# A change to a kernel

A Trainium2 kernel in raw Bass. Each change is traced through the code before it is run; then its result is given, and at the end why.

## The inputs

From the reference program:

~~~python
D_MODEL = 1024
BATCH = 1
SEQ = 512
DEPTH = 4
N_MIXERS = 3
N_A_LAYERS = (DEPTH + 2) // 3
N_B_LAYERS = (DEPTH + 1) // 3
N_C_LAYERS = DEPTH // 3
NORM_EPS = 1e-6
NEG_BIG = -1e30
LB_FLOOR = 1e-30
A_WIDTH = D_MODEL
A_HEAD_DIM = 128
A_HEADS = A_WIDTH // A_HEAD_DIM
A_CHUNK = 64
B_HEAD_DIM = 64
B_HEADS = D_MODEL // B_HEAD_DIM
B_WIDTH = B_HEADS * B_HEAD_DIM
DILATED_GROUPS = ((128, 1), (512, 4), (2048, 16))
B_N_GROUPS = len(DILATED_GROUPS)
ALIBI_MAX_EXP = 8.0
C_WIDTH = D_MODEL
C_CHUNK = 128
C_GROUPS = 8
C_GROUP_DIM = C_WIDTH // C_GROUPS
kernel_name = 'hybrid_hgrn2_dilated_gmlp'
_drawn_inputs = setup_inputs
def setup_inputs(seed: int = 0) -> dict:
    key = jax.random.key(seed)
    ks = jax.random.split(key, 16)
    nrm = jax.random.normal
    f32 = jnp.float32
    return {
        'x': nrm(ks[0], (BATCH, SEQ, D_MODEL), f32),
        'norm_w': 1.0 + 0.02 * nrm(ks[1], (DEPTH, D_MODEL), f32),
        'a_w_in': nrm(ks[2], (N_A_LAYERS, D_MODEL, 4 * A_WIDTH), f32) * D_MODEL ** -0.5,
        'a_lower_bounds': 0.1 * nrm(ks[3], (N_A_LAYERS, A_WIDTH), f32),
        'a_o_norm_w': 1.0 + 0.02 * nrm(ks[4], (N_A_LAYERS, A_HEAD_DIM), f32),
        'a_w_out': nrm(ks[5], (N_A_LAYERS, A_WIDTH, D_MODEL), f32) * A_WIDTH ** -0.5,
        'b_w_in': nrm(ks[6], (N_B_LAYERS, D_MODEL, (3 * B_N_GROUPS + 1) * B_WIDTH), f32) * D_MODEL ** -0.5,
        'b_q_norm_w': 1.0 + 0.02 * nrm(ks[7], (N_B_LAYERS, B_N_GROUPS, B_HEAD_DIM), f32),
        'b_k_norm_w': 1.0 + 0.02 * nrm(ks[8], (N_B_LAYERS, B_N_GROUPS, B_HEAD_DIM), f32),
        'b_w_out': nrm(ks[9], (N_B_LAYERS, B_WIDTH, D_MODEL), f32) * B_WIDTH ** -0.5,
        'c_w_in': nrm(ks[10], (N_C_LAYERS, D_MODEL, 3 * C_WIDTH), f32) * D_MODEL ** -0.5,
        'c_v_norm_w': 1.0 + 0.02 * nrm(ks[11], (N_C_LAYERS, C_WIDTH), f32),
        'c_v_norm_b': 0.02 * nrm(ks[12], (N_C_LAYERS, C_WIDTH), f32),
        'c_w_s': nrm(ks[13], (N_C_LAYERS, C_GROUPS, C_CHUNK, C_CHUNK), f32) * C_CHUNK ** -0.5,
        'c_b_s': 1.0 + 0.1 * nrm(ks[14], (N_C_LAYERS, C_GROUPS, C_CHUNK), f32),
        'c_w_out': nrm(ks[15], (N_C_LAYERS, C_WIDTH, D_MODEL), f32) * C_WIDTH ** -0.5,
    }
def setup_inputs(seed=0):
    import zlib
    import numpy as np
    out = dict(_drawn_inputs(seed))
    spreads = {}
    factors = {'a_lower_bounds': 8.0,
     'a_o_norm_w': 3.845,
     'b_q_norm_w': 8.0,
     'b_k_norm_w': 8.0,
     'c_v_norm_w': 8.0,
     'c_v_norm_b': 8.0}
    for name, (base, spread) in spreads.items():
        noise = np.random.default_rng([zlib.crc32(name.encode()), seed]).standard_normal(out[name].shape)
        drawn = base * np.exp(spread * noise) if base else spread * noise
        out[name] = __import__('jax').numpy.asarray(drawn.astype(out[name].dtype))
    for name, factor in factors.items():
        out[name] = (out[name] * factor).astype(out[name].dtype)
    return out
~~~

## The kernel

This version passes the check below. Parts that the changes do not touch are left out, as marked.

~~~python
from contextlib import ExitStack
import numpy as np
import concourse.bass as bass
from concourse import mybir
F32 = mybir.dt.float32
F32R = mybir.dt.float32r
U8 = mybir.dt.uint8
ALU = mybir.AluOpType
ACT = mybir.ActivationFunctionType
AX = mybir.AxisListType.X
P = 128
D = 1024
# ... lines 13 to 15 left out
HEADS = D // P
# ... lines 17 to 98 left out
    before = np.where(j >= i, j - i - P, MASKED)
# ... lines 100 to 108 left out
def build(nc, x, norm_w, a_w_in, a_lower_bounds, a_o_norm_w, a_w_out, b_w_in, b_q_norm_w, b_k_norm_w,
# ... lines 110 to 116 left out
    with ctx:
# ... lines 118 to 167 left out
        a_kt = a_q2[:, 1, 0:3 * P].rearrange("p (t c) -> p t c", t=3)
# ... lines 169 to 210 left out
        ps = [ctx.enter_context(nc.psum_tensor(f"ps{n}", [P, S], F32)) for n in (0, 1)]
        scores2 = ctx.enter_context(nc.psum_tensor("scores2", [P, 2 * S], F32))
        ps += [scores2[:, 0:S], scores2[:, S:2 * S]]
        ps += [ctx.enter_context(nc.psum_tensor(f"ps{n}", [P, S], F32)) for n in range(4, 8)]
# ... lines 215 to 218 left out
        spare = ps[7]
        slot_banks = (score, (obank, spare), score, turn)
# ... lines 221 to 271 left out
        kT_ready = sem("kT_ready")
        kT_done = sem("kT_done")
        kv_ready = sem("kv_ready")
# ... lines 275 to 365 left out
        def h_banks(n, t):
            if t == 1:
                return score
            if t == 2:
                return (obank, spare)
# ... lines 371 to 392 left out
        def wide_bank(n, t):
            return acc[t] if t < 2 else ((obank, spare) if n == 2 else score)[t - 2]
# ... lines 395 to 397 left out
        def _(sp):
# ... lines 399 to 414 left out
            def load_layer(n, w, parts):
                per = len(parts)
                def body(j, par, proj, mix, end):
                    if proj:
# ... lines 419 to 460 left out
        def _(pool):
# ... lines 462 to 472 left out
            def layer_a(idx):
                H0 = HEADS * idx
                def body(j, par, proj, mix, end):
# ... lines 476 to 499 left out
                    if proj:
# ... lines 501 to 503 left out
                        if head:
                            pool.wait_ge(kT_ready, head)
# ... lines 506 to 515 left out
        def _(pe):
# ... lines 517 to 552 left out
            def spread_norm():
                for half in range(2):
                    nc.tensor.matmul((obank, spare)[half][:], ones_row, norm_row[:, half * S:(half + 1) * S],
# ... lines 556 to 594 left out
            def lead_in(n):
# ... lines 596 to 613 left out
                if n == 0:
                    pe.wait_ge(h_lo, 6)
                    pe.wait_ge(s_const, 16 * SMALL_CONSTANTS)
                    nc.tensor.transpose(spare[:, 0:40], vec_rows[:], ident[0:40, 0:40]).then_inc(s_vecT, 1)
# ... lines 618 to 642 left out
            def layer_a(n, idx):
                H0 = HEADS * idx
                def body(j, par, proj, mix, end):
# ... lines 646 to 648 left out
                    later = not static(h) or h > H0
                    def turn_v():
                        pe.wait_ge(v_act, h + 1)
                        if later:
# ... lines 653 to 657 left out
                    def own_and_pairs():
                        pe.wait_ge(qk_done, h + 1)
                        if later:
# ... lines 661 to 668 left out
                    def quad_scores(r):
# ... lines 670 to 672 left out
                        if r == 0 and later:
# ... lines 674 to 699 left out
                    def turn_k():
                        pe.wait_ge(keys_moved, h * LEVELS + LEVELS)
                        if later:
                            pe.wait_ge(kT_done, h)
                        for t in range(TT - 1):
                            last = nc.tensor.transpose(spare[:, t * P:(t + 1) * P],
                                                       k_level(2, prev)[:, t * P:(t + 1) * P], ident[:])
                        last.then_inc(kT_ready, 1)
                    def states():
                        pe.wait_ge(kT_done, h + 1)
                        pe.wait_ge(vT_done, h + 1)
                        pe.wait_ge(sd_done, h * KEPT + KEPT)
                        for t in range(TT - 1):
                            last = nc.tensor.matmul(score[0][:, t * P:(t + 1) * P], a_kt[:, t], a_vt[:, t],
                                                    start=True, stop=True)
                        last.then_inc(kv_ready, 1)
                    def values():
                        pe.wait_ge(sd_spread, h * SPREAD + SPREAD)
                        pe.wait_ge(st_step, h * 3 + 3)
                        if later:
# ... lines 720 to 727 left out
                    def turn_o():
# ... lines 729 to 735 left out
                        first = static(i) and i == 0
                        if c == 0 and not first:
                            pe.wait_ge(v_act, i + H0)
                        if c == 1 and not first:
                            pe.wait_ge(gate_done, i + H0)
                        if c == 2:
                            pe.wait_ge(f_act, i + (H0 + 1))
                        if c == 3:
                            pe.wait_ge(q_done, i + (H0 + 1))
                    last_proj = static(i) and i == HEADS - 1
                    def gate_bank(*ks):
                        for k in ks:
                            if k == 0:
                                pe.wait_ge(lo_done, chunk(IN0[n], len(A_PARTS), HEADS // 2 - 1, 1, 3) + 1)
                                pe.wait_ge(q_done, H0 + HEADS)
                            last = feature_step(acc[1][:], a_last_ring(1, 3), k)
                            if k < KT - 1:
                                last.then_inc(h_free, 1)
                            else:
                                last.then_inc(acc_ready, 1)
                    def first_tile(*ks):
                        for k in ks:
                            if k == 0:
                                pe.wait_ge(v_act, h + 1)
                            wide(n, k, (0,))
                    def third_tile(*ks):
                        for k in ks:
                            wide(n, k, (2,))
                    def last_tile(*ks):
                        for k in ks:
                            if k == 0:
                                pe.wait_ge(sd_spread, h * SPREAD + SPREAD)
                            wide(n, k, (3,))
                    def second_tile(*ks):
                        for k in ks:
                            if k == 0:
                                pe.wait_ge(gate_done, h + 1)
                            wide(n, k, (1,))
                    def second_half(*ks):
                        for k in ks:
                            wide(n, k, (2, 3))
                    def scores():
                        own_and_pairs()
                        for r in range(len(QUADS)):
                            quad_scores(r)
                    if mix and not proj:
                        turn_v()
                        gate_bank(3, 4, 5, 6, 7)
                        scores()
                        first_tile(0, 1)
                        second_tile(0, 1)
                        first_tile(2)
                        second_tile(2)
                        first_tile(3)
                        second_tile(3)
                        first_tile(4)
                        second_tile(4)
                        first_tile(5)
                        turn_k()
                        second_tile(5)
                        turn_o()
                        states()
                        last_tile(0, 1, 2)
                        values()
                        third_tile(0, 1, 2)
                        first_tile(6)
                        second_tile(6)
                        second_half(3, 4)
# ... lines 804 to 820 stand in the diff
                        c, k = divmod(ks, KT)
                        if proj and static(i) and i == 0 and c < 2:
                            last = feature_step(acc[c][:, 256:S], a_ring(par, c), k, slice(256, S))
                            if k == KT - 1:
                                last.then_inc(acc_ready, 1)
                        elif proj and not (last_proj and c == 3):
                            if k == 0:
                                pe.wait_ge(lo_done, chunk(IN0[n], len(A_PARTS), j, par, c) + 1)
                                bank_free(c)
                            last = feature_step(acc[c % 2][:], a_ring(par, c), k)
                            if k == KT - 1:
                                last.then_inc(acc_ready, 1)
                        for step in steps.get(ks, ()):
                            step()
                iterations(body)
            def layer_b(n):
                def body(j, par, proj, mix, end):
                    i = j * 2 + par
                    h = i - 1
                    prev = 1 - par
                    later = not static(h) or h > 0
                    def turn_qk(b, h=h, later=later):
                        g, part = divmod(b, 2)
                        if b < 6:
                            pe.wait_ge(qn_done, h * 3 + (g + 1))
                        else:
                            pe.wait_ge(vf_done, h + 1)
                        if b >= 2:
                            pe.wait_ge(qkT_done, h * B_TURNS + (b - 1))
                        elif later:
                            pe.wait_ge((w_copied, w_diff)[b], h)
                        for t in range(TT):
                            of = b_raw[:, g * 4 + t, part * P:(part + 1) * P] if b < 6 else b_vf[:, t * P:(t + 1) * P]
                            last = nc.tensor.transpose(turn[b % 2][:, t * P:(t + 1) * P], of, ident[:])
                        last.then_inc(qkT_ready, 1)
                    def scores(w):
                        stream = w // 2
                        if w % 2 == 0:
                            pe.wait_ge(qkT_done, h * B_TURNS + (6 if stream else 2))
                        if w == 0 and later:
                            pe.wait_ge(s_biased, h * B_SLOTS - 1)
                        if w == 1 and later:
                            pe.wait_ge(mg_sub, h)
                            pe.wait_ge(t_copied, h)
                        if w == 2:
                            pe.wait_ge(s_biased, h * B_SLOTS + 1)
                        if w == 3:
                            pe.wait_ge(pT_act, h * B_SLOTS + 2)
                            pe.wait_ge(pT_dve, h * B_SLOTS + 2)
                        for k in range(2):
                            u = 2 * w + k
                            t = u % TT
                            tile = slice(t * P, (t + 1) * P)
                            for g in (1, 2) if stream else (0,):
                                for e in range(2):
                                    head = slice(e * 64, e * 64 + 64)
                                    if stream:
                                        to, keys = slice((g - 1) * P, g * P), tile
                                    else:
                                        to, keys = slice(keys_from(u), 2 * P), slice(max(t - 1, 0) * P, (t + 1) * P)
                                    last = nc.tensor.matmul(slot_half(slot_banks[w][e], k)[:, to], b_qk[head, 2 * g, tile],
                                                            b_qk[head, 2 * g + 1, keys], start=True, stop=True)
                                    if k == 1 and g != 1:
                                        last.then_inc(s_ready, 1)
                    def turn_p(w):
                        pe.wait_ge(p_done, h * B_SLOTS + (w + 1))
                        if w == 2:
# ... lines 888 to 897 left out
                    def values(w):
# ... lines 899 to 904 left out
                        for at in range(keys_from(w), 4 * P, P):
# ... lines 906 to 908 left out
                            for e in range(2):
                                head = slice(e * 64, e * 64 + 64)
                                last = nc.tensor.matmul((obank, spare)[stream][head, t * P:(t + 1) * P], v[:, head],
# ... lines 912 to 943 left out
                    if mix and not proj:
# ... lines 945 to 958 left out
                        values(0)
                        scores(3)
                        values(1)
# ... lines 962 to 969 left out
                        values(2)
                        values(3)
                        second_half(4, 5, 6)
                        return
                    steps = {}
                    if mix:
                        for b in range(B_TURNS):
                            steps.setdefault(QK_TURNS[b], []).append(lambda b=b: turn_qk(b))
                        for w in range(B_SLOTS):
                            steps.setdefault(SCORES_AT[w // 2], []).append(lambda w=w: scores(w))
                        for w in range(B_SLOTS):
                            steps.setdefault(VALUES_AT[w // 2], []).append(lambda w=w: values(w))
                            steps.setdefault(TURN_AT[w], []).append(lambda w=w: turn_p(w))
                        steps[57] = [turn_lse]
                    if static(i) and i == HEADS - 1:
                        steps[74] = [lambda: turn_qk(0, i, True)]
                        steps[77] = [lambda: turn_qk(1, i, True)]
# ... lines 987 to 991 left out
                    for ks in range(begin, B_BANKS * KT):
                        v, k = divmod(ks, KT)
                        if proj:
# ... lines 995 to 1015 left out
                        for step in steps.get(ks, ()):
# ... lines 1017 to 1078 left out
        def _(act):
            def split_hi(slot, landed_at, ring, n):
                act.wait_ge(raw_landed[slot], landed_at)
                nc.scalar.activation(w_hi[:, ring], raw[:, slot], ACT.Copy).then_inc(hi_done, 1)
# ... lines 1083 to 1109 left out
            def first_norm():
                square(0, 0)
                square(0, 1)
                h_hi_parts(0, 0)
                split_first(0, (0,))
                h_hi_parts(0, 1)
                for half in range(2):
                    if half == 0:
                        act.wait_ge(nrow_spread, 2)
                    nc.scalar.activation(norm_b[:, half * S:(half + 1) * S], (obank, spare)[half][:],
                                         ACT.Copy).then_inc(nrow_copied, 1)
                square(0, 2)
                split_first(0, (1,))
                square(0, 3)
                h_hi_parts(0, 2)
                h_hi_parts(0, 3)
            def norm(n):
                if n == 0:
                    first_norm()
                    return
                for t in range(TT):
                    square(n, t)
                    if n == 1 and t == 3:
                        split_first(1, (3,))
                    if t:
                        h_hi_parts(n, t - 1)
                    if n == 1 and t == 2:
                        act.wait_ge(out_ready, OUT_UNITS - 1)
                        split_first(1, (2,))
                    if n == 1 and t == 3:
                        set_hi(0)
                h_hi_parts(n, TT - 1)
                if n == 1:
                    set_hi(1)
            def set_hi(t):
                if t == 0:
                    act.wait_ge(out_ready, OUT_UNITS)
                act.wait_ge(h_hi, 8 + 2 * t + 2)
                nc.scalar.activation(spread(op_hi, t), gathered(e_hi, t), ACT.Copy).then_inc(op_hi_set, 1)
            def h_hi_part(n, t, half):
                act.wait_ge(xT_done, 8 * n + 2 * t + half + 1)
                nc.scalar.activation(h_part(hi_bufs, n, t, half), turned_part(n, t, half),
                                     ACT.Copy).then_inc(h_hi, 1)
            def h_hi_parts(n, t):
                for half in range(2):
                    h_hi_part(n, t, half)
            def split_y(n, k):
                act.wait_ge(y_done, KT * n + k + 1)
                nc.scalar.activation(op_hi[:, k], y[:, k], ACT.Copy).then_inc(y_hi, 1)
            def output_chunks(n):
                split_out(n, (7,))
                if n + 1 < layers:
                    act.wait_ge(out_ready, OUT_UNITS * n + WIDE)
                    split_first(n + 1, (0, 1, 2, 3) if n == 1 else (0, 1))
            def layer_a(n, idx):
                H0, A0, per = HEADS * idx, ACC0[n], len(A_PARTS)
                def body(j, par, proj, mix, end):
                    i = j * 2 + par
                    h = i + (H0 - 1)
                    later = not static(h) or h > H0
                    def gate_sigmoid():
                        act.wait_ge(acc_ready, i * 4 + A0)
                        if not static(h) or h > 0:
                            act.wait_ge(gate_done, h)
                        nc.scalar.activation(a_sig[:, 1], acc[1][:], ACT.Sigmoid).then_inc(g_act, 1)
                    def freed_y(*ks):
                        for k in ks:
                            act.wait_ge(h_free, (KT - 1) * (2 * idx) + k + 1)
# ... lines 1178 to 1189 stand in the diff
                            act.wait_ge(rs_done, of)
                        nc.scalar.activation(a_ss[:, 1], a_ss[:, 0], ACT.Sqrt, scale=1.0 / P,
                                             bias=eps[:]).then_inc(oroot_done, 1)
                    def spread_windows():
                        act.wait_ge(sd_done, h * KEPT + KEPT)
                        for w in range(WINDOWS):
                            of = slice(w * WINDOW, (w + 1) * WINDOW)
                            last = nc.scalar.activation(a_sd[of, :, of], a_sw[of], ACT.Copy)
                        last.then_inc(sd_spread, 1)
                    def keep_blocks():
                        act.wait_ge(g_ready, h * G_STEPS + G_STEPS)
                        act.wait_ge(sd_done, h * KEPT + 5)
                        if later:
                            act.wait_ge(o_ready, h)
                        for group, tiles, w, at in ((0, slice(0, 2), 0, 0), (1, slice(2, 4), 0, 0), (2, slice(0, 3), 1, 0),
                                                    (3, slice(3, 4), 1, 0), (3, slice(0, 4), 2, 64)):
                            wide, count = (3 - w) * WINDOW, tiles.stop - tiles.start
                            at += QUAD_AT[-1][1]
                            of = score[1][group * WINDOW:(group + 1) * WINDOW, at:at + count * wide]
                            last = nc.scalar.activation(a_sd[w * WINDOW:(w + 1) * WINDOW, tiles, (w + 1) * WINDOW:],
                                                        of.rearrange("p (t c) -> p t c", t=count), ACT.Copy)
# ... lines 1211 to 1216 stand in the diff
                        root(h - 1)
                        keep_blocks()
                        split_out(n, (4,))
                        spread_windows()
                    if proj:
                        if static(i) and i == 0:
                            if n:
                                act.wait_ge(out_ready, OUT_UNITS * n)
                        else:
                            act.wait_ge(acc_ready, i * 4 + A0)
                        ring = a_last_ring if static(i) and i == HEADS - 1 else a_ring
                        split_chunks(IN0[n], per, j, par, (2, 3), ring)
                        act.wait_ge(acc_ready, i * 4 + (A0 + 1))
                        if not (static(i) and i < 2):
                            act.wait_ge(g_ready, i * G_STEPS + G_STEPS * (H0 - 1))
                        if not (static(i) and i + H0 == 0):
                            act.wait_ge(kf_done, i + H0)
                        nc.scalar.activation(a_t[:, par, 0:S], acc[0][:], ACT.Sigmoid)
                        nc.scalar.activation(a_sig[:, 2], acc[0][:], ACT.Sigmoid, scale=-1.0).then_inc(f_act, 1)
                        if last_proj:
                            split_out(n, (0,))
                        if mix:
                            keep_blocks()
                            spread_windows()
                        act.wait_ge(acc_ready, i * 4 + (A0 + 2))
                        if not (static(i) and i + H0 == 0):
                            act.wait_ge(q_done, i + H0)
# ... lines 1244 to 1257 stand in the diff
                    if last_proj:
                        act.wait_ge(acc_ready, i * 4 + (A0 + 3))
                        split_out(n, (2,))
                    if proj:
                        act.wait_ge(acc_ready, i * 4 + (A0 + 3))
                        if not (static(i) and i < 2):
                            act.wait_ge(vT_ready, i + (H0 - 1))
                        nc.scalar.activation(a_v[:, par], acc[0][:], ACT.Copy).then_inc(v_act, 1)
                    if last_proj:
                        split_out(n, (3,))
                    if mix:
                        act.wait_ge(o_ready, h + 1)
                        if not static(h) or h > 0:
                            act.wait_ge(oms_done, h)
                        nc.scalar.activation(a_sq, obank[:].rearrange("p (t c) -> p t c", t=TT),
                                             ACT.Square).then_inc(sq_done, 1)
                        if not last_proj:
                            root(h)
                iterations(body)
            def layer_b(n):
                B0, per = ACC0[n], len(B_PARTS)
                def body(j, par, proj, mix, end):
                    i = j * 2 + par
                    h = i - 1
                    later = not static(h) or h > 0
                    prev = 1 - par
                    def qk_out(b, h=h, later=later):
                        act.wait_ge(qkT_ready, h * B_TURNS + (b + 1))
                        if later:
                            act.wait_ge(s_ready, h * 8)
                            if b < 2:
                                act.wait_ge(bo_ready, h * B_SLOTS)
                        g, part = divmod(b, 2)
                        col = 18 + 3 * part + g
                        of, to = turn[b % 2][:], b_qk[:, b]
                        if g < 2 and static(h) and h == 0:
                            of, to = by_tile(turn[b % 2]), (tile_token, tile_residue)[g](to)
                        elif g == 0:
                            of, to = by_residue(turn[b % 2]), by_token(to)
                        nc.scalar.activation(to, of, ACT.Copy, scale=vec[:, col:col + 1]).then_inc(qkT_done, 1)
                    def v_out():
                        act.wait_ge(qkT_ready, h * B_TURNS + B_TURNS)
                        if later:
                            act.wait_ge(bo_ready, h * B_SLOTS - 2)
                        nc.scalar.activation(b_v0, turn[0][:].rearrange("p (t c) -> p t c", t=TT),
                                             ACT.Copy).then_inc(qkT_done, 1)
                    def exps(w, units):
                        act.wait_ge(m_done, h * B_SLOTS + (w + 1))
                        if later:
                            act.wait_ge(l_done, h * B_SLOTS + (w + 1 - B_SLOTS))
                        for k in units:
                            u = 2 * w + k
                            for e in range(2):
                                p = b_s[w % 2][:, k, e, keys_from(u):]
                                nc.scalar.activation(p, p, ACT.Exp, bias=b_m[:, 2 * u + e:2 * u + e + 1],
                                                     accum_out=b_l[:, 2 * u + e:2 * u + e + 1]).then_inc(e_done, 1)
                    def p_out(w):
                        act.wait_ge(pT_ready, h * 8 + (2 * w + 1))
                        if w > 1 or w == 0 and later:
                            act.wait_ge(bo_ready, h * B_SLOTS + w - 1)
                        first = keys_from(w)
                        nc.scalar.activation(b_p[w][:, 0, first:], turn[0][:, first:], ACT.Copy).then_inc(pT_act, 1)
                    def log_sums():
                        act.wait_ge(e_done, h * 16 + 16)
                        if later:
                            act.wait_ge(lse_done, h)
                        nc.scalar.activation(b_lnl, b_l, ACT.Ln).then_inc(lnl_done, 1)
                    def weight_copy():
                        act.wait_ge(lseT_ready, h * 2 + 1)
                        if later:
                            act.wait_ge(mg_mul, h)
                        nc.scalar.activation(b_w, turn[0][:], ACT.Copy).then_inc(w_copied, 1)
# ... lines 1330 to 1332 left out
                    def dilated_out():
                        act.wait_ge(bo_ready, h * B_SLOTS + B_SLOTS)
                        if later:
                            act.wait_ge(mg_add, h)
                        nc.scalar.activation(by_token(b_t), by_residue(spare), ACT.Copy).then_inc(t_copied, 1)
                    def gate_sigmoid():
                        act.wait_ge(bgate_done, h + 1)
                        if later:
                            act.wait_ge(y_done, h + KT * n)
                        nc.scalar.activation(b_sg, b_g[:, prev], ACT.Sigmoid).then_inc(sg_done, 1)
                    def unit(u):
# ... lines 1344 to 1349 left out
                        else:
# ... lines 1351 to 1354 left out
                            last = nc.scalar.activation(to, bank[:, 256:512].rearrange("p (g c) -> p g c", g=2), ACT.Copy)
                        last.then_inc(u_act, 1)
                    def group0_v():
                        act.wait_ge(acc_ready, i * B_BANKS + (B0 + V0_BANK + 1))
                        if mix:
                            act.wait_ge(qkT_ready, h * B_TURNS + B_TURNS)
                        nc.scalar.activation(by_token(b_vf), by_residue(acc[0]), ACT.Copy).then_inc(vf_done, 1)
                    def gate():
# ... lines 1363 to 1365 left out
                        nc.scalar.activation(by_token(b_g[:, par]), by_residue(acc[1]), ACT.Copy).then_inc(bgate_done, 1)
# ... lines 1367 to 1379 left out
                    if mix and not proj:
# ... lines 1381 to 1387 left out
                        v_out()
# ... lines 1389 to 1413 left out
                    if proj:
# ... lines 1415 to 1436 left out
                    if mix:
                        for b in range(B_TURNS):
                            plan.append((QK_TURNS[b] + 1, v_out if b == 6 else lambda b=b: qk_out(b)))
# ... lines 1440 to 1455 left out
            def layer_c(n):
                C0 = ACC0[n]
                def weights_out():
                    act.wait_ge(cwT_ready, 1)
                    for half in range(2):
                        last = nc.scalar.activation(c_wt[:, half * 4:half * 4 + 4],
                                                    turn[half][:].rearrange("p (g c) -> p g c", g=4), ACT.Copy)
# ... lines 1463 to 1523 left out
        def _(dve):
# ... lines 1525 to 1534 left out
            def scale(n, t):
# ... lines 1536 to 1542 left out
                for half in range(2):
# ... lines 1544 to 1546 left out
                    weight = (obank, spare)[half][:] if n == 0 and t < 2 else norm_b[:, cols]
# ... lines 1548 to 1607 left out
            def bounds():
                steps = [0]
                def step(ins):
                    steps[0] += 1
                    ins.then_inc(bound_step, 1)
                    dve.wait_ge(bound_step, steps[0])
                dve.wait_ge(s_vecT, 1)
                nc.vector.tensor_copy(vec[:], spare[:, 0:40]).then_inc(vec_step, 1)
# ... lines 1616 to 1633 left out
            def layer_a(n, idx):
# ... lines 1635 to 1639 left out
                def body(j, par, proj, mix, end):
# ... lines 1641 to 1643 left out
                    later = not static(h) or h > H0
# ... lines 1645 to 1721 left out
                    def spread_before():
                        if later:
# ... lines 1724 to 1745 left out
                    def carry():
                        dve.wait_ge(kv_ready, h + 1)
                        if later:
                            dve.wait_ge(o_ready, h)
                        nc.vector.tensor_copy(a_st[:, 0], score[0][:, 0:P]).then_inc(st_step, 1)
                        for t in (1, 2):
                            dve.wait_ge(st_step, h * 3 + t)
                            decay = a_t[:, prev, 2 * S - 8 + t:2 * S - 7 + t]
                            nc.vector.scalar_tensor_tensor(a_st[:, t], a_st[:, t - 1], decay,
                                                           score[0][:, t * P:(t + 1) * P],
                                                           ALU.mult, ALU.add).then_inc(st_step, 1)
                    def o_squares(of):
                        dve.wait_ge(sq_done, of + 1)
                        nc.vector.tensor_reduce(a_ss[:, 0], a_sq, AX, ALU.add).then_inc(oms_done, 1)
                    def o_norm(of):
                        dve.wait_ge(oroot_done, of + 1)
                        nc.vector.reciprocal(a_ss[:, 2], a_ss[:, 1]).then_inc(rs_done, 1)
                        dve.wait_ge(rs_done, of + 1)
                        if not static(of) or of > H0:
                            dve.wait_ge(oT_ready, of)
                        nc.vector.tensor_tensor(a_on, obank[:].rearrange("p (t c) -> p t c", t=TT),
                                                a_ss[:, 2].unsqueeze(2).to_broadcast([P, TT, P]),
                                                ALU.mult).then_inc(on_done, 1)
                    def into_y():
                        dve.wait_ge(oT_ready, h)
                        nc.vector.scalar_tensor_tensor(y[:, i - 2], turn[1][:], vec[:, 16 + idx:17 + idx],
                                                       a_gate[:, par], ALU.mult, ALU.mult).then_inc(y_done, 1)
                    last_proj = static(i) and i == HEADS - 1
                    ring = a_last_ring if last_proj else a_ring
                    def keep(*which):
                        for n in which:
                            if n:
                                kept(n)
                            if n == 0:
                                keep_own()
                            elif n == 1:
                                keep_pairs()
                            else:
                                keep_quad((n - 2) // 3, (n - 2) % 3 + 1)
                    if mix and not proj:
                        split_lo_out(n, 2)
                        split_lo_out(n, 3)
                        split_y(n, 0)
                        split_y(n, 1)
                        gate()
                        split_y(n, 2)
                        o_squares(h - 1)
                        split_y(n, 3)
                        spread_before()
                        taken(3)
                        keep(0, 1, 2, 3, 4)
                        split_y(n, 4)
                        split_y(n, 5)
                        keep(5)
                        move_queries(5, a_q2[:, 0], h, prev, 3)
                        keep(6)
                        move_queries(6, a_q2[:, 0], h, prev, 4)
                        keep(7)
                        o_norm(h - 1)
                        into_y()
                        carry()
                        split_y(n, 6)
                        for c in (4, 5, 6):
                            split_lo_out(n, c)
                        o_squares(h)
                        o_norm(h)
                        return
                    if mix:
# ... lines 1814 to 1822 stand in the diff
                            dve.wait_ge(s_mask, 16)
                        spread_before()
                        taken(2)
                        keep(0, 1)
                        taken(3)
                        keep(2, 3, 4)
                    split_lo_chunk(IN0[n], len(A_PARTS), j, par, 3, ring)
                    if last_proj:
                        split_lo_out(n, 0)
                    forget()
                    for level in range(3):
                        if mix:
                            keep(5 + level)
                        decays((level,))
                    if mix:
                        move_queries(5, a_q2[:, 0], h, prev, 3)
                        move_queries(6, a_q2[:, 0], h, prev, 4)
                    query()
                    decays((3, 4))
                    products()
                    decays((5, 6))
                    pair_products()
                    if last_proj:
# ... lines 1846 to 1851 stand in the diff
                    move_queries(0, a_q[:, par], head, par, 0)
                    far_queries(0)
                    farthest_queries(0)
                    if mix and not last_proj:
                        o_squares(h)
                    next_queries(0)
                    if mix and not last_proj:
                        o_norm(h)
                    for r in range(1, len(QUADS)):
                        far_queries(r)
                        farthest_queries(r)
                        if r == 1:
                            next_queries(1)
                iterations(body)
            def layer_b(n):
                B0 = ACC0[n]
                dve.wait_ge(s_dist, 16)
                def body(j, par, proj, mix, end):
                    i = j * 2 + par
                    h = i - 1
                    prev = 1 - par
                    later = not static(h) or h > 0
                    def unit(u):
                        bank = acc[UNIT_BANK[u] % 2]
                        t = u % TT
                        dve.wait_ge(u_act, i * B_UNITS + (u + 1))
                        if mix and t == 0:
                            dve.wait_ge(qkT_ready, h * B_TURNS + (4 if u < TT else 6))
                        if u < TT:
                            nc.vector.tensor_copy(b_raw[:, 0:2 * TT].rearrange("p (g t) c -> p g t c", g=2)[:, :, t],
                                                  bank[:].rearrange("p (g c) -> p g c", g=2))
                        else:
                            nc.vector.tensor_copy(b_raw[:, 2 * TT + t], bank[:, 0:256])
                        if u == 0 and not (static(i) and i == 0):
                            dve.wait_ge(broot_done, i)
                        if u < TT:
                            to = b_ss[:, 0:32].rearrange("p (g t c) -> p g t c", g=2, t=TT)[:, :, t]
                            nc.vector.tensor_reduce(to, b_sq.rearrange("p (g c d) -> p g c d", g=2, c=4),
                                                    AX, ALU.add).then_inc(u_dve, 1)
                        else:
                            nc.vector.tensor_reduce(b_ss[:, 32 + 4 * t:36 + 4 * t],
                                                    b_sq[:, 0:256].rearrange("p (c d) -> p c d", c=4),
                                                    AX, ALU.add).then_inc(u_dve, 1)
                    def invert(at=0, of=slice(0, 3 * TT * 4)):
                        dve.wait_ge(broot_done, i + 1 + at)
                        nc.vector.reciprocal(b_rs[:, of], b_rs[:, of]).then_inc(brs_done, 1)
                    def norm_qk(groups=(0, 1, 2), at=0):
                        dve.wait_ge(brs_done, i + 1 + at)
                        for g in groups:
                            q = b_raw[:, g * 4:g * 4 + 4].rearrange("p t (c d) -> p (t c) d", c=4)
                            r = b_rs[:, g * 16:g * 16 + 16].unsqueeze(2).to_broadcast([P, 16, 64])
                            nc.vector.tensor_tensor(q, q, r, ALU.mult).then_inc(qn_done, 1)
                    def bias(w):
                        stream = w // 2
                        to_s = b_s[w % 2]
                        if w > 1 or later:
                            dve.wait_ge(pT_ready, h * 8 + 2 * (w - 1))
                        for e in range(2):
                            dve.wait_ge(s_ready, h * 8 + (2 * w + e + 1))
                            for g in (1, 2) if stream else (0,):
                                to = slice((g - 1) * P, g * P) if stream else slice(0, 2 * P)
                                dist = b_dist[:, 2 * P * stream:][:, to]
                                ratio = slope[:, bass.ds(h * 2 + (16 * g + e), 1)]
                                of = slot_banks[w][e][:].rearrange("p (k c) -> p k c", k=2)
                                if w == 0:
                                    nc.vector.scalar_tensor_tensor(to_s[:, 0, e, P:], dist[:, P:], ratio, of[:, 0, P:],
                                                                   ALU.mult, ALU.add)
# ... lines 1919 to 1950 left out
                    def p_out(w):
                        dve.wait_ge(pT_ready, h * 8 + (2 * w + 2))
                        if w > 1 or w == 0 and later:
# ... lines 1954 to 1956 left out
                    def log_weights():
# ... lines 1958 to 1960 left out
                        if later:
# ... lines 1962 to 1978 left out
                    def into_y():
                        dve.wait_ge(mg_sub, h + 1)
                        dve.wait_ge(w_sig, h + 1)
                        nc.vector.tensor_tensor(b_d, b_d, b_w, ALU.mult).then_inc(mg_mul, 1)
                        dve.wait_ge(mg_mul, h + 1)
                        nc.vector.tensor_tensor(b_d, b_d, b_t, ALU.add).then_inc(mg_add, 1)
                        dve.wait_ge(mg_add, h + 1)
                        dve.wait_ge(bg_done, h + 1)
                        nc.vector.tensor_tensor(y[:, h], b_d, b_sg, ALU.mult).then_inc(y_done, 1)
                    if mix and not proj:
# ... lines 1989 to 2014 left out
                        into_y()
                        return
                    plan = []
                    if proj:
# ... lines 2019 to 2039 left out
                    if mix:
# ... lines 2041 to 2049 left out
                        plan.append((64, into_y))
# ... lines 2051 to 2187 left out
~~~

## The check

Each version is built for the chip and then run in the instruction-level simulator with its race detector on. The run must end, and the outputs must be finite and agree with the reference within bounds. A version can fail by a data race, a semaphore race, a deadlock, NaN or inf, wrong values, a read of memory that it has not written, or a refusal by the build. The simulator fills memory that was never written with NaN and refuses most reads of bytes that still belong to an earlier tile.

## Change 1, to the kernel above

~~~diff
--- before.py
+++ after.py
@@ -804,17 +804,15 @@
                         return
                     steps = {}
                     if mix:
-                        steps[1] = [turn_v]
+                        steps[17] = [turn_v, turn_k]
+                        steps[20] = [turn_o, states] if end else [states]
+                        steps[25] = [values]
                         steps[6] = [scores]
-                        steps[21] = [turn_k]
-                        steps[23] = [states]
-                        steps[27] = [values]
                     if last_proj:
                         for k in range(3):
                             steps[24 + k] = [lambda k=k: gate_bank(k)]
-                    if end:
-                        steps.setdefault(3, []).append(turn_o)
                     if end and not mix:
+                        steps[3] = [turn_o]
                         for k in (KT - 3, KT - 2):
                             steps[3].append(lambda k=k: wide(n, k, (2, 3)))
                     for ks in range(len(A_PARTS) * KT):
@@ -1178,12 +1176,18 @@
                             split_y(n, k)
                     if mix and proj:
                         gate_sigmoid()
-                    if mix:
+                    def v_out():
                         act.wait_ge(vT_ready, h + 1)
                         if later:
                             act.wait_ge(o_ready, h)
                         nc.scalar.activation(a_vt, turn[0][:].rearrange("p (t c) -> p t c", t=TT),
                                              ACT.Copy).then_inc(vT_done, 1)
+                    def k_out():
+                        act.wait_ge(kT_ready, h + 1)
+                        if later:
+                            act.wait_ge(kv_ready, h)
+                        nc.scalar.activation(a_kt, spare[:, 0:3 * P].rearrange("p (t c) -> p t c", t=3),
+                                             ACT.Copy).then_inc(kT_done, 1)
                     def root(of):
                         act.wait_ge(oms_done, of + 1)
                         if not static(of) or of > 0:
@@ -1211,6 +1215,7 @@
                         last.then_inc(sd_spread, 1)
                     last_proj = static(i) and i == HEADS - 1
                     if mix and not proj:
+                        v_out()
                         freed_y(0, 1, 2)
                         gate_sigmoid()
                         freed_y(3, 4, 5)
@@ -1244,14 +1249,13 @@
                         nc.scalar.activation(a_sig[:, 0], acc[1][:], ACT.Sigmoid).then_inc(q_act, 1)
                         if last_proj:
                             split_out(n, (1,))
-                        else:
+                        if mix:
+                            v_out()
+                            k_out()
+                        if not last_proj:
                             split_chunks(IN0[n], per, j if par == 0 else j + 1, 1 - par, (0, 1), a_ring)
-                    if mix:
-                        act.wait_ge(kT_ready, h + 1)
-                        if later:
-                            act.wait_ge(kv_ready, h)
-                        nc.scalar.activation(a_kt, spare[:, 0:3 * P].rearrange("p (t c) -> p t c", t=3),
-                                             ACT.Copy).then_inc(kT_done, 1)
+                    if mix and not proj:
+                        k_out()
                     if mix and not proj:
                         freed_y(6)
                         split_out(n, (5, 6))
@@ -1814,9 +1818,9 @@
                         gate()
                     if proj:
                         split_lo_chunk(IN0[n], len(A_PARTS), j, par, 2, ring)
-                    if end:
-                        into_y()
                     if not proj:
+                        if end:
+                            into_y()
                         return
                     if mix:
                         if static(h) and h == 0:
@@ -1846,6 +1850,8 @@
                         split_lo_out(n, 1)
                     if mix:
                         carry()
+                    if end:
+                        into_y()
                     if not last_proj:
                         for c in (0, 1):
                             split_lo_chunk(IN0[n], len(A_PARTS), j if par == 0 else j + 1, 1 - par, c, a_ring)
~~~

### Trace

1. The diff, hunk by hunk.
 - PE `layer_a` steps: `turn_v` moves from 1 to 17 (bank `turn[0]`, `vT_ready`). `turn_k` moves from 21 to 17 (`spare`, `kT_ready`). `states` moves from 23 to 20 (`score[0]`, `kv_ready`). `values` moves from 27 to 25. `turn_o` moves from 3 to 20 in mix trips (`turn[1]`) and stays at 3 for `end and not mix`.
 - ACT: the copy into `a_vt` becomes `v_out`, and the copy into `a_kt` becomes `k_out` (`vT_done`, `kT_done`).
 - ACT, tail trip (`mix and not proj`): `v_out()` comes first.
 - ACT, projecting trip: `v_out()` and `k_out()` follow `q_act`, ahead of `split_chunks(... (0, 1) ...)`. The tail keeps `k_out()` in its old place.
 - DVE: `into_y()` stays early only when `not proj`.
 - DVE: otherwise `into_y()` follows `carry()`.

2. PE numbering. `ks` runs over `len(A_PARTS) * KT`. With `c, k = divmod(ks, KT)`, KT is 8 (`first_tile`..`gate_bank` name k 0..7, D/P = 8) and c reaches 3, giving ks 0..31. c=0 holds ks 0-7, c=1 holds 8-15, c=2 holds 16-23 and c=3 holds 24-31. An ordinary middle trip such as i=4, h=3 (H0=0) now issues scores at 6, `turn_v`, `turn_k` at 17, `turn_o`, `states` at 20, and `values` at 25.

3. Does `states` at 20 wait on an ACT copy that in turn needs later PE work? `states` waits `kT_done, h + 1` and `vT_done, h + 1`. ACT reaches `v_out` after `acc_ready, i * 4 + (A0 + 2)`, which needs banks c=0 and c=1, complete at ks 15. It also needs `q_done, i + H0`, from DVE's previous trip. Then `vT_ready, h + 1` and `kT_ready, h + 1` come from ks 17. All of it precedes ks 20 on PE, so this closes.

4. Does ACT pass `keep_blocks` and `spread_windows` before that? They wait `sd_done, h * KEPT + 5` and `h * KEPT + KEPT`, from DVE's `keep(0..4)` and `keep(5 + level)`. Those follow the scores at ks 6 and the forget activation `f_act`, which ACT issues before `keep_blocks`. `g_ready` has its increments on left-out lines, but `scores` keeps its place at ks 6. Nothing printed there needs ks 17 or later.

5. Can the later `v_out` lose the data in `a_v`? Turning head h reads `a_v[:, prev]`, written in the previous trip. ACT's new `a_v[:, par]` write waits `vT_ready, i + (H0 - 1)`, which is the turn of head i-2 that used the same half. At i=4 that is 3, and `turn_v` in trip 3 raised it to 3. This closes.

6. `a_kt` is `a_q2[:, 1, 0:3 * P]`. Does the earlier copy land while the scores still read `a_q2`? `k_out` waits `kT_ready, h + 1`, whose increment sits on the last transpose at ks 17, after the scores at ks 6. The Trainium skill's TensorE page says matmuls start and complete in program order, so those reads are finished. DVE's two printed `a_q2` targets are `a_q2[:, 0]`. The targets inside `far_queries` are left out, but the calls stay after `carry`, which waits `kv_ready, h + 1`, so `states` has finished reading `a_kt` by then.

7. `into_y` after `carry`: it waits `oT_ready, h`. At i=4 that is 3, meaning heads 0..2 turned, and `turn_o` is issued at ks 20 of this trip. `turn_o` needs the normalised output from DVE's previous trip. `carry` needs `states`, just behind `turn_o`. The following `o_norm(h)` waits `oT_ready, of` = 3, also met. `a_gate[:, par]` belongs to head i-2, and `gate()` for head i comes in the next trip, after `into_y`. No cycle appears here. The wait that protects `turn[1]` inside `turn_o` is on left-out lines.

8. Boundary trips. At i=0, `mix` is false and neither 17, 20 nor 25 is set. At the `not proj, end` trip after the tail, `steps[3] = [turn_o]` is set before the two `append` calls, so the key exists. In `mix and not proj` PE returns before `steps`. DVE likewise returns from its own tail block, which already has an `into_y`, so none is doubled.

9. The last projecting trip is i = HEADS - 1 = 7, with mix true and `last_proj` true. The table is built in this order: `steps[25] = [values]`, then
 `if last_proj: for k in range(3): steps[24 + k] = [lambda k=k: gate_bank(k)]`.
 The loop assigns keys 24, 25 and 26; it does not append. Is any of these already taken? Key 25 is. With k=1, `steps[25]` becomes `[gate_bank(1)]` and `values` drops out of the table. Before the change `values` was at 27, outside 24..26, so nothing collided. No other key holds `values`, so head h = H0 + 6 never gets its values matmuls.

10. Who waits for it? The end of `values` lies in the left-out lines. Its result is the `obank` content that ACT squares after `act.wait_ge(o_ready, h + 1)`. `o_ready` counts one per head: `o_ready, h` guards `keep_blocks`, `v_out` and DVE's `carry`. Of the PE steps named in the table, only `values` fits that count. In layer 0 at i=7, h=6, ACT waits for 7. Trips 1..6 issued `values` for heads 0..5, giving 6.

11. Could the tail's `values` (head 7) supply the seventh increment? PE continues through ks 31. In the tail, `turn_v` waits `v_act, 8`, which ACT raised before its `o_ready` wait. PE may advance further, but `values()` there is issued after `states()`, which waits `kT_done, 8`. That increment comes from ACT's tail `k_out()`, behind ACT's stuck `o_ready, 7` wait. ACT cannot pass without PE's `values`, and PE cannot reach `values` without ACT's `k_out`. The ring is closed on every schedule.

12. DVE in the same trip: `carry` completes, since `states` at 20 was issued. Then `into_y` for head 5 completes with the printed `turn_o`. Its tail `o_squares(h - 1)` waits `sq_done, 7`, which ACT never issues. DVE supplies nothing to `o_ready`, so it gives no way out.

13. Ranking. The overwritten key 25 is certain and stops layer 0 at its last projecting trip. A bank conflict in earlier trips would depend on left-out lines of `own_and_pairs`, `turn_v` and `values`; no printed line shows one. Finite wrong values would need the run to reach its end, which step 11 excludes. The forecast is a hang: ACT waits on `o_ready` for a head whose `values` was dropped from the table.

Verdict before the run: it deadlocks (chance of passing: 2 in 100).

### Result

The version deadlocked.

~~~text
DeadlockException: Deadlock detected!
simulate(): machine quiescent with 17 timeline(s) still parked — deadlock:
  core 0 I-12444: parked on SemWait { wait: SyncWait { sync_type: semaphore, id: 166, ant_name: Some("o_ready"), wait_mode: sem_ge_imm, wait_value: Some(7), wait_reg: None }, receive_overhead_ns: 7 }
  core 0 I-130: parked on SemWait { wait: SyncWait { sync_type: semaphore, id: 118, ant_name: Some("lo_done"), wait_mode: sem_ge_imm, wait_value: Some(35), wait_reg: None }, receive_overhead_ns: 0 }
  core 0 I-2479: parked on SemWait { wait: SyncWait { sync_type: semaphore, id: 163, ant_name: Some("far_done"), wait_mode: sem_ge_imm, wait_value: Some(48), wait_reg: None }, receive_overhead_ns: 12 }
[cut]
~~~

## Trying a fix

Step 9 found the fault, and step 10 explains the line `o_ready` with `wait_value: Some(7)`: six heads supplied six increments. A repair must keep `values` and `gate_bank(1)` together at key 25; appending keeps the new place. The `lo_done` 35 and `far_done` 48 waits belong to other timelines.

~~~diff
--- before.py
+++ after.py
@@ -811,5 +811,5 @@
                     if last_proj:
                         for k in range(3):
-                            steps[24 + k] = [lambda k=k: gate_bank(k)]
+                            steps.setdefault(24 + k, []).append(lambda k=k: gate_bank(k))
                     if end and not mix:
                         steps[3] = [turn_o]
~~~

Key 25 now runs `values` and then `gate_bank(1)`, so `o_ready` can reach 7. `values` waits for `carry`, fed by `states` at 20, and no printed wait before `carry` needs `gate_bank(1)`. The matmuls on `acc[1]` keep their order, and no memory is added. The risk is a fault the hang hid: the tail trip and the second A layer were not completed, and the guards on `turn[1]` around the moved `into_y` are left out. The earlier trips having run weighs for a pass. Chance of passing: 82 in 100.

The patched version passed the check.

The run confirms that appending ends the deadlock; the patched version was not run on a chip. The patch cures the fault, restores the lost `values`, and gives up no part of the change or printed overlap. The try says that a repair must keep both steps at key 25. That is too strict, since it is enough that neither list replaces the other: `values` could also go at key 27 in the last projecting trip, its place before the change (not run). That `values` raises `o_ready` is inferred, since the increment is on a left-out line; the run fits it.

## Why change 1 failed

The rule comes from the code: assigning to a dictionary key replaces the list stored there. Before the change `values` stood at `steps[27]`, outside the keys 24 to 26 that the `gate_bank` loop assigns, so the plain assignment did no harm. The instruction is absent from the emitted program, so a chip would hang as well (not run). The Trainium skill's page on hangs names unsatisfiable semaphore waits as a cause.

The trace in hindsight. The forecast was right, and step 9 decided it by finding key 25 assigned twice. Steps 10 and 11 carried it to the wait on `o_ready` and closed off the tail as a source.

One clause of step 4 is too broad: DVE calls `keep(0, 1)` and `keep(2, 3, 4)` before `forget()`, so in the printed order only the `keep(5 + level)` calls stand behind it. The forecast does not rest on that clause.

Step 10 inferred that `values` raises `o_ready`, because the increment is in left-out lines; the message and the one-line repair support it. Step 12 names a later DVE wait, and DVE may stop sooner, on left-out lines. Steps 4, 6 and 7 left doubts about `g_ready`, `far_queries` and the wait guarding `turn[1]`, and step 13 about a bank conflict. The patched version keeps those placements and passed, which settles them for the simulator only.

To carry over. When a change renumbers steps in a table keyed by position, list every key per kind of trip, the special last one included, and check whether a later plain assignment lands on a key already filled.
